# A change to a kernel

A Trainium2 kernel in Tile. Each change is traced through the code before it is run; then its result is given, and at the end why.

## The inputs

From the reference program:

~~~python
D_MODEL = 1024
BATCH = 1
SEQ = 1024
DEPTH = 1
CHUNK = 64
D_MIX = D_MODEL
D_POOL = D_MIX // 2
POOL_WINDOWS = (2, 4, 8, 16)
N_POOL_GROUPS = len(POOL_WINDOWS)
POOL_GROUP = D_POOL // N_POOL_GROUPS
D_SGU = D_MIX - D_POOL
SGU_HEADS = 4
SGU_HEAD_DIM = D_SGU // SGU_HEADS
SGU_BLOCK = 128
D_IN = D_POOL + 2 * D_SGU
PEER_HEADS = 8
N_KEYS = 128
N_EXPERTS = N_KEYS * N_KEYS
PEER_TOPK = 16
D_QUERY = 256
D_HALF = D_QUERY // 2
PEER_TOKEN_BLOCK = 128
EPS = 1e-6
kernel_name = "hybrid_pool_sgu_peer_block"
_drawn_inputs = setup_inputs
def setup_inputs(seed: int = 0) -> dict:
    key = jax.random.key(seed)
    ks = jax.random.split(key, 16)
    f32 = jnp.float32
    L, D = DEPTH, D_MODEL
    x = jax.random.normal(ks[0], (BATCH, SEQ, D), f32)
    norm1_g = 1.0 + 0.02 * jax.random.normal(ks[1], (L, D), f32)
    w_in = jax.random.normal(ks[2], (L, D, D_IN), f32) * D ** -0.5
    pool_w = jax.random.normal(ks[3], (L, N_POOL_GROUPS, POOL_GROUP, POOL_GROUP), f32) * POOL_GROUP ** -0.5
    pool_scale = 1.0 + 0.02 * jax.random.normal(ks[4], (L, D_POOL), f32)
    sgu_norm_g = 1.0 + 0.02 * jax.random.normal(ks[5], (L, D_SGU), f32)
    sgu_w = jax.random.normal(ks[6], (L, SGU_HEADS, SGU_BLOCK, SGU_BLOCK), f32) * SGU_BLOCK ** -0.5
    sgu_b = 1.0 + 0.02 * jax.random.normal(ks[7], (L, SGU_HEADS, SGU_BLOCK), f32)
    w_out = jax.random.normal(ks[8], (L, D_MIX, D), f32) * D_MIX ** -0.5
    norm2_g = 1.0 + 0.02 * jax.random.normal(ks[9], (L, D), f32)
    peer_wq = jax.random.normal(ks[10], (L, D, PEER_HEADS * D_QUERY), f32) * D ** -0.5
    peer_keys = jax.random.normal(ks[11], (L, 2, PEER_HEADS, N_KEYS, D_HALF), f32) * D_HALF ** -0.5
    peer_u = jax.random.normal(ks[12], (L, N_EXPERTS, D), f32) * D ** -0.5
    peer_v = jax.random.normal(ks[13], (L, N_EXPERTS, D), f32) * PEER_HEADS ** -0.5
    final_g = 1.0 + 0.02 * jax.random.normal(ks[14], (D,), f32)
    return {"x": x, "norm1_g": norm1_g, "w_in": w_in, "pool_w": pool_w,
            "pool_scale": pool_scale, "sgu_norm_g": sgu_norm_g, "sgu_w": sgu_w,
            "sgu_b": sgu_b, "w_out": w_out, "norm2_g": norm2_g, "peer_wq": peer_wq,
            "peer_keys": peer_keys, "peer_u": peer_u, "peer_v": peer_v,
            "final_g": final_g}
def setup_inputs(seed=0):
    import zlib
    import numpy as np
    out = dict(_drawn_inputs(seed))
    spreads = {}
    factors = {'pool_scale': 11.663,
     'sgu_norm_g': 17.765,
     'sgu_b': 16.108,
     'norm2_g': 9.971,
     'final_g': 8.182}
    for name, (base, spread) in spreads.items():
        noise = np.random.default_rng([zlib.crc32(name.encode()), seed]).standard_normal(out[name].shape)
        drawn = base * np.exp(spread * noise) if base else spread * noise
        out[name] = __import__('jax').numpy.asarray(drawn.astype(out[name].dtype))
    for name, factor in factors.items():
        out[name] = (out[name] * factor).astype(out[name].dtype)
    return out
~~~

## The kernel

This version passes the check below.

~~~python
from contextlib import ExitStack
import concourse.bass as bass
import concourse.tile as tile
from concourse import mybir
from concourse.masks import make_identity
from concourse._compat import with_exitstack
F32 = mybir.dt.float32
F32R = mybir.dt.float32r
BF16 = mybir.dt.bfloat16
I32 = mybir.dt.int32
U32 = mybir.dt.uint32
AF = mybir.ActivationFunctionType
ALU = mybir.AluOpType
AX = mybir.AxisListType
P = 128
S = 1024
D = 1024
NDC = D // P
HALF = 512
DP = 512
DS = 512
NG = 4
WINDOWS = (2, 4, 8, 16)
PH = 8
NK = 128
TK = 16
NLIST = 2 * PH
EPS = 1e-6
NEG = -3.0e38
WC = 256
CHUNKS = ((0, False), (256, False), (512, True), (768, True))
N = 256
NB = N // P
ND = sum(N for _, dense in CHUNKS if dense)
DBLK = ND // P
D0 = S - ND
GROUP = 4
TB = 4
GT = 32
GI = 4
G1, G2, G3 = 2, 1, 40
SLOW, FEW = 128, 3
EARLY = (((0,), ()), ((), (0,)))
LATE = (((1,), ()), ((2,), (1,)), ((3,), (2,)), ((), (3,)))
RUNS = ((0, 1, 16), (1, 7, 8), (8, 8, 1))
NC = sum(na * nb for _, na, nb in RUNS)
@with_exitstack
def hybrid_block(ctx: ExitStack, tc: tile.TileContext, t: dict, out: bass.AP):
    nc = tc.nc
    ctx.enter_context(nc.allow_non_contiguous_dma(reason="small per-channel vectors"))
    const = ctx.enter_context(tc.tile_pool(name="const", bufs=1))
    rt = ctx.enter_context(tc.tile_pool(name="rt", bufs=S // N))
    hp = ctx.enter_context(tc.tile_pool(name="hp", bufs=2))
    gat = ctx.enter_context(tc.tile_pool(name="gat", bufs=5))
    sp = ctx.enter_context(tc.tile_pool(name="sp", bufs=2))
    dram = ctx.enter_context(tc.tile_pool(name="dram", bufs=1, space=bass.MemoryType.DRAM))
    ps = ctx.enter_context(tc.tile_pool(name="ps", bufs=4, space=bass.MemoryType.PSUM))
    ps1 = ctx.enter_context(tc.tile_pool(name="ps1", bufs=1, space=bass.MemoryType.PSUM))
    ident = const.tile([P, P], F32, name="ident")
    make_identity(nc, ident)
    iota_a = const.tile([P, TK, PH], BF16, name="iota_a")
    nc.gpsimd.iota(iota_a, pattern=[[1, TK], [0, PH]], base=0, channel_multiplier=0,
                   allow_small_or_imprecise_dtypes=True)
    iota_k = const.tile([P, NK], F32, name="iota_k")
    nc.gpsimd.iota(iota_k, pattern=[[1, NK]], base=0, channel_multiplier=0,
                   allow_small_or_imprecise_dtypes=True)
    inv = const.tile([P, NG, TK], F32, name="inv")
    for g, w in enumerate(WINDOWS):
        for s in range(TK):
            nc.gpsimd.memset(inv[:, g, s:s + 1], 1.0 / min(s + 1, w))
    wz = []
    for i in range(2):
        z = const.tile([P, 4, 63], F32, name=f"wz{i}")
        nc.gpsimd.memset(z, 0.0)
        wz.append(z)
    def rows(ap, n):
        return bass.AP(tensor=ap.tensor, offset=ap.offset, ap=[[0, P], [1, n]])
    def vec(name, n):
        v = const.tile([P, n], F32, name=name)
        nc.sync.dma_start(v, t[name])
        return v
    g1 = vec("norm1_g", NDC)
    psc = vec("pool_scale", NG)
    sg = vec("sgu_norm_g", NG)
    ptail = const.tile([P, NG, TK], F32, name="ptail")
    g2row = const.tile([P, D], F32, name="g2row")
    xdh = const.tile([P, NDC, ND], F32R, name="xdh")
    xdl = const.tile([P, NDC, ND], F32R, name="xdl")
    hS = dram.tile([S, D], F32, name="hS")
    G = dram.tile([NK // GI, ND // GT, P, GI, GT], F32, name="G")
    def rsqrt(pool, dst, ssum, scale, n):
        v = pool.tile([P, 8], F32, name="rs_v")[:, :n]
        a = pool.tile([P, 8], F32, name="rs_a")[:, :n]
        b = pool.tile([P, 8], I32, name="rs_b")[:, :n]
        nc.vector.tensor_scalar(v, ssum, -0.5 * scale, -0.5 * EPS, op0=ALU.mult, op1=ALU.add)
        nc.vector.tensor_single_scalar(b, v.bitcast(I32), 1, op=ALU.logical_shift_right)
        nc.vector.tensor_scalar(dst.bitcast(I32), b, -1.0, float(0x5F3759DF + 0x40000000 - 0x00400000),
                                op0=ALU.mult, op1=ALU.add)
        for _ in range(3):
            nc.vector.tensor_mul(a, dst, dst)
            nc.vector.tensor_mul(a, a, v)
            nc.vector.scalar_tensor_tensor(dst, a, 1.5, dst, op0=ALU.add, op1=ALU.mult)
    def f32(r):
        return r.bitcast(F32)
    def split(hi, lo, src, by=None):
        nc.scalar.activation(hi, src, AF.Copy)
        if by is not None:
            by.tensor_sub(lo, src, f32(hi))
        else:
            nc.vector.scalar_tensor_tensor(lo, src, 1.0, f32(hi), op0=ALU.mult, op1=ALU.subtract)
    def mm3(dst, lhs, rhs, first=True, last=True):
        n = len(lhs)
        for c in range(n):
            (lh, ll), (rh, rl) = lhs[c], rhs[c]
            nc.tensor.matmul(dst, lh, rh, start=first and c == 0, stop=False)
            nc.tensor.matmul(dst, lh, rl, start=False, stop=False)
            nc.tensor.matmul(dst, ll, rh, start=False, stop=last and c == n - 1)
    routed = {}
    r2s = {}
    found = {}
    r2d = {}
    picked = {}
    turned = {}
    later = []
    def flush():
        todo = list(later)
        later.clear()
        for f in todo:
            f()
    def project(fr, name, col, xs, by_token, by):
        his, los = [], []
        for half in range(2):
            raw = fr.tile([P, 4, WC], F32, name="w_raw", bufs=2)
            nc.sync.dma_start(raw, t[name][half * HALF:(half + 1) * HALF, col:col + WC]
                              .rearrange("(c p) e -> p c e", p=P))
            hi = fr.tile([P, 4, WC], F32R, name="w_hi", bufs=3)
            lo = fr.tile([P, 4, WC], F32R, name="w_lo", bufs=3)
            split(hi, lo, raw, by)
            his.append(hi)
            los.append(lo)
        res = []
        for x in xs:
            dst = ps.tile([P, 2, N], F32, name="mm")
            for i in range(2):
                part = slice(i * P, (i + 1) * P)
                lhs, rhs = [], []
                for c in range(NDC):
                    hi, lo = his[c // 4][:, c % 4, :], los[c // 4][:, c % 4, :]
                    if by_token:
                        lhs.append((x[0][:, c, part], x[1][:, c, part]))
                        rhs.append((hi, lo))
                    else:
                        lhs.append((hi[:, part], lo[:, part]))
                        rhs.append((x[0][:, c, :], x[1][:, c, :]))
                mm3(dst[:, i, :], lhs, rhs)
            res.append(dst)
        flush()
        return res
    class Chunk:
        def __init__(self, fc, fr, tk, t0):
            self.fc, self.fr, self.tk, self.t0 = fc, fr, tk, t0
            o = t0 % ND
            self.a = xdh[:, :, o:o + N], xdl[:, :, o:o + N]
        def tmp(self, cols):
            return self.fr.tile([P, 2 * (TK + N)], F32, name="tmp", bufs=4)[:, :cols]
        def project(self, name, col, x, by_token):
            return project(self.fr, name, col, [x], by_token, nc.gpsimd if self.t0 else None)
        def mix(self):
            fc, fr, t0 = self.fc, self.fr, self.t0
            xh = fc.tile([P, NDC, N], F32R, name="xh")
            xl = fc.tile([P, NDC, N], F32R, name="xl")
            for c in range(0, NDC, 2):
                raw = self.tmp(2 * N).rearrange("p (c s) -> p c s", c=2)
                nc.sync.dma_start(raw, t["xT"][c * P:(c + 2) * P, t0:t0 + N].rearrange("(c p) s -> p c s", p=P))
                for i in range(2):
                    g = g1[:, c + i:c + i + 1]
                    nc.scalar.activation(xh[:, c + i, :], raw[:, i, :], AF.Copy, scale=g)
                    nc.vector.scalar_tensor_tensor(xl[:, c + i, :], raw[:, i, :], g, f32(xh[:, c + i, :]),
                                                   op0=ALU.mult, op1=ALU.subtract)
            x = (xh, xl)
            r1 = r1s[:, t0 // P:t0 // P + NB]
            rB = fc.tile([P, N], F32, name="rB")
            def spread():
                pr = ps.tile([P, 2, N], F32, name="mm")[:, 0, :]
                for k in range(NB):
                    nc.tensor.transpose(pr[:, k * P:(k + 1) * P], r1[:, k:k + 1].to_broadcast([P, P]), ident)
                nc.scalar.activation(rB, pr, AF.Copy)
            later.append(spread)
            rB2 = rB[:, None, :].to_broadcast([P, 2, N])
            ah, al = self.a
            vn = fc.tile([P, NB, DS], F32, name="vn")
            for q in range(2):
                pv, = self.project("w_in", DP + DS + q * WC, x, True)
                for k in range(NB):
                    nc.scalar.activation(vn[:, k, q * WC:(q + 1) * WC], pv[:, k, :], AF.Gelu_apprx_tanh,
                                         scale=r1[:, k:k + 1])
                yield
            mv = fr.tile([P, NB, 2], F32, name="mv")
            for k in range(NB):
                st = fr.tile([P, 6], F32, name="bn")
                nc.vector.bn_stats(st, vn[:, k, :])
                nc.vector.bn_aggr(mv[:, k, :], st)
            rv = fr.tile([P, NB], F32, name="rv")
            rsqrt(fr, rv, mv[:, :, 1], 1.0, NB)
            for k in range(NB):
                nc.vector.tensor_scalar(vn[:, k, :], vn[:, k, :], mv[:, k, 0:1], rv[:, k:k + 1],
                                        op0=ALU.subtract, op1=ALU.mult)
            L = TK
            for q in range(2):
                pz, = self.project("w_in", q * WC, x, False)
                z = self.tmp(2 * (L + N)).rearrange("p (e s) -> p e s", e=2)
                if t0 == 0:
                    nc.vector.memset(z[:, :, 0:L], 0.0)
                else:
                    nc.vector.tensor_copy(z[:, :, 0:L], ptail[:, 2 * q:2 * q + 2, :])
                nc.vector.tensor_mul(z[:, :, L:], pz, rB2)
                if t0 + N < S:
                    nc.vector.tensor_copy(ptail[:, 2 * q:2 * q + 2, :], z[:, :, N:N + L])
                ds = []
                for e in range(2):
                    g = 2 * q + e
                    win = WINDOWS[g]
                    cur = z[:, e]
                    k = 1
                    while k < win:
                        nxt = fc.tile([P, L + N], F32, name="sums", bufs=2)
                        lo = 2 * k - 1
                        nc.vector.tensor_add(nxt[:, lo:], cur[:, lo:], cur[:, lo - k:L + N - k])
                        cur = nxt
                        k *= 2
                    d = fc.tile([P, N], F32, name="d", bufs=3)
                    nc.vector.scalar_tensor_tensor(d, cur[:, L:], 1.0 / win, z[:, e, L:],
                                                   op0=ALU.mult, op1=ALU.subtract)
                    if t0 == 0:
                        nc.vector.tensor_mul(d[:, 0:TK], cur[:, L:L + TK], inv[:, g, :])
                        nc.vector.tensor_sub(d[:, 0:TK], d[:, 0:TK], z[:, e, L:L + TK])
                    ds.append((g, d))
                def pooled(ds=ds):
                    py = ps.tile([P, 2, N], F32, name="mm")
                    for e, (g, d) in enumerate(ds):
                        nc.tensor.matmul(py[:, e, :], pw[:, g, :], d, start=True, stop=True)
                    for e, (g, d) in enumerate(ds):
                        nc.scalar.activation(ah[:, g, :], py[:, e, :], AF.Copy, scale=psc[:, g:g + 1])
                        nc.vector.scalar_tensor_tensor(al[:, g, :], py[:, e, :], psc[:, g:g + 1], f32(ah[:, g, :]),
                                                       op0=ALU.mult, op1=ALU.subtract)
                later.append(pooled)
                yield
            for q in range(2):
                pu, = self.project("w_in", DP + q * WC, x, False)
                u = self.tmp(2 * N).rearrange("p (e s) -> p e s", e=2)
                nc.vector.tensor_mul(u, pu, rB2)
                nc.scalar.activation(u, u, AF.Gelu_apprx_tanh)
                def gated(q=q, u=u):
                    pg = ps.tile([P, 2, N], F32, name="mm")
                    gt = self.tmp(2 * N).rearrange("p (e s) -> p e s", e=2)
                    for e in range(2):
                        hd = 2 * q + e
                        for k in range(NB):
                            nc.tensor.matmul(pg[:, e, k * P:(k + 1) * P], vn[:, k, hd * P:(hd + 1) * P],
                                             wsT[:, hd, :], start=True, stop=True)
                        nc.vector.scalar_tensor_tensor(gt[:, e, :].rearrange("p (k i) -> p k i", i=P),
                                                       pg[:, e, :].rearrange("p (k i) -> p k i", i=P),
                                                       sg[:, hd:hd + 1],
                                                       sbrow[:, hd:hd + 1, :].to_broadcast([P, NB, P]),
                                                       op0=ALU.mult, op1=ALU.add)
                    nc.vector.tensor_mul(gt, u, gt)
                    split(ah[:, NG + 2 * q:NG + 2 * q + 2, :], al[:, NG + 2 * q:NG + 2 * q + 2, :], gt)
                later.append(gated)
                yield
        def stream(self, h):
            fr, t0 = self.fr, self.t0
            ah, al = self.a
            ss2 = fr.tile([P, NB], F32, name="ss2")
            for k in range(NB):
                sq = fr.tile([P, D], BF16, name="sq", bufs=1)
                nc.scalar.activation(sq, h[k], AF.Square, accum_out=ss2[:, k:k + 1])
                nc.sync.dma_start(hS[t0 + k * P:t0 + (k + 1) * P, :], h[k])
            for k in range(NB):
                nc.vector.tensor_mul(h[k], h[k], g2row)
                for q in range(2):
                    p = ps.tile([P, 4, P], F32, name="mm")
                    for c in range(4):
                        dc = 4 * q + c
                        nc.tensor.transpose(p[:, c, :], h[k][:, dc * P:(dc + 1) * P], ident)
                    dst = (slice(None), slice(4 * q, 4 * q + 4), slice(k * P, (k + 1) * P))
                    split(ah[dst], al[dst], p)
            self.r2 = rt.tile([P, NB], F32, name="r2")
            rsqrt(fr, self.r2, ss2, 1.0 / D, NB)
        def best(self, q, ks, qT):
            tk = self.tk
            pk = ps.tile([P, NB, 2, NK], F32, name="mm")
            for k in range(NB):
                top, tix = self.tops[k]
                for e in range(2):
                    nc.tensor.matmul(pk[:, k, e, :], qT[:, e, k * P:(k + 1) * P], ks[:, e, :],
                                     start=True, stop=True)
                sc = tk.tile([P, 2, NK], F32, name="sc", bufs=4)
                nc.scalar.activation(sc, pk[:, k], AF.Copy, scale=self.r2[:, k:k + 1])
                for e in range(2):
                    top16(tk, top[:, 2 * q + e, :], tix[:, 2 * q + e, :], sc[:, e, :], NK)
    def residual(chunks):
        flush()
        fc, fr = chunks[0].fc, chunks[0].fr
        hs = []
        for i, c in enumerate(chunks):
            h = [fr.tile([P, D], F32, name="h", bufs=NB) if i == 0 else
                 fc.tile([P, D], F32, name=f"h{k}", tag=("xh", "xl")[k]) for k in range(NB)]
            for k in range(NB):
                nc.sync.dma_start(h[k], t["x"][c.t0 + k * P:c.t0 + (k + 1) * P, :])
            hs.append(h)
        for q in range(4):
            po = project(fr, "w_out", q * WC, [c.a for c in chunks], True, nc.gpsimd if chunks[0].t0 else None)
            for h, p in zip(hs, po):
                for k in range(NB):
                    hq = h[k][:, q * WC:(q + 1) * WC]
                    nc.vector.tensor_add(hq, hq, p[:, k, :])
            yield
        for c, h in zip(chunks, hs):
            c.stream(h)
    def score(chunks):
        fr, tk = chunks[0].fr, chunks[0].tk
        for c in chunks:
            c.tops = []
            for k in range(NB):
                r2s[c.t0 // P + k] = c.r2[:, k:k + 1]
                top = tk.tile([P, NLIST, TK], F32, name="top", bufs=4)
                tix = tk.tile([P, NLIST, TK], U32, name="tix", bufs=4)
                c.tops.append((top, tix))
        for q in range(NLIST // 2):
            ks = fr.tile([P, 2, NK], F32, name="ks")
            nc.sync.dma_start(ks, t["keysT"][2 * q:2 * q + 2].rearrange("l e k -> e l k"))
            pq = project(fr, "wq", q * WC, [c.a for c in chunks], False, nc.gpsimd if chunks[0].t0 else None)
            for c, p in zip(chunks, pq):
                qT = c.tmp(2 * N).rearrange("p (e s) -> p e s", e=2)
                nc.scalar.activation(qT, p, AF.Copy)
                later.append(lambda c=c, q=q, ks=ks, qT=qT: c.best(q, ks, qT))
            yield
        for c in chunks:
            for k in range(NB):
                found[c.t0 // P + k] = c.tops[k]
    def top16(tk, vals, ids, src, n):
        rest = tk.tile([P, NK], F32, name="rest", bufs=2)[:, :n]
        nc.vector.max(vals[:, 0:8], src)
        nc.vector.max_index(ids[:, 0:8], vals[:, 0:8], src)
        nc.vector.match_replace(rest, vals[:, 0:8], src, NEG)
        nc.vector.max(vals[:, 8:16], rest)
        nc.vector.max_index(ids[:, 8:16], vals[:, 8:16], rest)
    def pick(tk, b):
        r2 = r2s[b]
        top, tix = found.pop(b)
        dense = b >= D0 // P
        if dense:
            r2d[b - D0 // P] = r2
        tv = top.rearrange("p (h q) k -> p h q k", q=2)
        lists = tk.tile([P, 2, TK, PH], BF16, name="lists", bufs=1)
        nc.vector.tensor_copy(lists, tix.rearrange("p (h q) k -> p q k h", q=2))
        cs = tk.tile([P, PH, NC], F32, name="cs", bufs=1)
        o = 0
        for a0, na, nb in RUNS:
            n = na * nb
            nc.vector.tensor_tensor(cs[:, :, o:o + n].rearrange("p h (a b) -> p h a b", b=nb),
                                    tv[:, :, 0, a0:a0 + na, None].to_broadcast([P, PH, na, nb]),
                                    tv[:, :, 1, None, 0:nb].to_broadcast([P, PH, na, nb]), op=ALU.add)
            o += n
        best = tk.tile([P, PH, TK], F32, name="best", bufs=1)
        pos = tk.tile([P, PH, TK], U32, name="pos", bufs=1)
        for hh in range(PH):
            top16(tk, best[:, hh, :], pos[:, hh, :], cs[:, hh, :], NC)
        gate = tk.tile([P, PH, TK], F32, name="gate", bufs=1)
        nc.vector.tensor_tensor(gate, best, best[:, :, 0:1].to_broadcast([P, PH, TK]), op=ALU.subtract)
        nc.scalar.activation(gate, gate, AF.Exp)
        den = tk.tile([P, PH], F32, name="den", bufs=1)
        nc.vector.reduce_sum(den, gate, axis=AX.X)
        nc.vector.reciprocal(den, den)
        gate_kh = (tk if dense else rt).tile([P, TK, PH], F32, name="gate_kh", bufs=2 if dense else S // P - DBLK)
        nc.vector.tensor_tensor(gate_kh, gate.rearrange("p h k -> p k h"),
                                den[:, None, :].to_broadcast([P, TK, PH]), op=ALU.mult)
        gate = gate_kh.rearrange("p k h -> p (k h)")
        def two(name, dt):
            return [tk.tile([P, TK, PH], dt, name=f"{name}{i}", bufs=2 if dt == F32 else 1) for i in range(2)]
        qi, ri = two("qr", U32)
        pos_kh = pos.rearrange("p h k -> p k h")
        nc.vector.tensor_single_scalar(qi, pos_kh, 3, op=ALU.logical_shift_right)
        nc.vector.tensor_single_scalar(ri, pos_kh, 7, op=ALU.bitwise_and)
        q, r = two("qrf", BF16)
        nc.vector.tensor_copy(q, qi)
        nc.vector.tensor_copy(r, ri)
        ab = two("ab", BF16)
        single = tk.tile([P, TK, PH], BF16, name="single", bufs=1)
        nc.vector.scalar_tensor_tensor(single, q, 9.0, r, op0=ALU.is_equal, op1=ALU.mult)
        nc.vector.tensor_scalar(ab[0], q, -1.0, 0.0, op0=ALU.add, op1=ALU.max)
        nc.vector.tensor_add(ab[0], ab[0], single)
        nc.vector.tensor_scalar(ab[1], q, 1.0, 8.0, op0=ALU.is_equal, op1=ALU.mult)
        nc.vector.tensor_add(ab[1], ab[1], r)
        nc.vector.tensor_sub(ab[1], ab[1], single)
        keys = two("key", F32)
        for i in range(2):
            eq = tk.tile([P, TK, TK, PH], BF16, name="eq", tag="eq", bufs=1)
            nc.vector.tensor_tensor(eq, iota_a[:, :, None, :].to_broadcast([P, TK, TK, PH]),
                                    ab[i][:, None].to_broadcast([P, TK, TK, PH]), op=ALU.is_equal)
            nc.vector.tensor_tensor(eq, eq, lists[:, i, :, None, :].to_broadcast([P, TK, TK, PH]), op=ALU.mult)
            for m in (8, 4, 2):
                nc.vector.tensor_add(eq[:, 0:m], eq[:, 0:m], eq[:, m:2 * m])
            nc.vector.tensor_add(keys[i], eq[:, 0], eq[:, 1])
        i1, i2 = [x.rearrange("p k h -> p (k h)") for x in keys]
        if dense:
            picked[b] = (i1, i2, gate)
        else:
            nc.vector.scalar_tensor_tensor(i1, i1, float(NK), i2, op0=ALU.mult, op1=ALU.add)
            idx = rt.tile([P, P], U32, name="idx", bufs=S // P - DBLK)
            nc.vector.tensor_copy(idx, i1)
            picked[b] = (i1,)
            routed[b] = (r2, gate, idx)
    def turn(rd, b):
        dense = b >= D0 // P
        res = []
        for src, name in zip(picked.pop(b), ("i1T", "i2T", "gateT")):
            p = ps.tile([P, HALF], F32, name="mm")[:, :P]
            nc.tensor.transpose(p, src, ident)
            d = rd.tile([P, P], F32, name=name, bufs=DBLK) if dense else rt.tile([P, P], U32, name="idxT", bufs=S // P - DBLK)
            nc.vector.tensor_copy(d, p)
            res.append(d)
        turned[b] = tuple(res)
    count = [0]
    def gather(table, ids):
        few = count[0] < SLOW or count[0] % 5 < FEW
        rowt = gat.tile([P, D], F32, name="rowt", bufs=FEW) if few else gat.tile([P, D], F32, name="rows", bufs=5 - FEW)
        count[0] += 1
        nc.gpsimd.indirect_dma_start(out=rowt, out_offset=None, in_=t[table],
                                     in_offset=bass.IndirectOffsetOnAxis(ap=ids, axis=0))
        return rowt
    def sparse_u(b):
        r2, gate, idx = routed[b]
        act = sp.tile([P, P], F32, name="act")
        h = hp.tile([P, D], F32, name="h")
        nc.sync.dma_start(h, hS[b * P:(b + 1) * P, :])
        xp = ps1.tile([P, D], F32, name="xp")
        nc.vector.scalar_tensor_tensor(xp, h, r2, g2row, op0=ALU.mult, op1=ALU.mult)
        for j in range(P):
            r = gather("peer_u", idx[:, j:j + 1])
            junk = sp.tile([P, D], BF16, name="junk", bufs=1)
            nc.vector.scalar_tensor_tensor(junk, r, 1.0, xp, op0=ALU.mult, op1=ALU.mult,
                                           accum_out=act[:, j:j + 1])
            yield
        w = sp.tile([P, P], F32, name="w")
        nc.scalar.activation(w, act, AF.Gelu_apprx_tanh)
        nc.vector.tensor_mul(w, w, gate)
        pw_ = ps1.tile([P, D], F32, name="xp")[:, :P]
        nc.tensor.transpose(pw_, w, ident)
        wT = sp.tile([P, P], F32, name="wT")
        nc.vector.tensor_copy(wT, pw_)
        routed[b] = wT
    def sparse_v(b):
        wT = routed[b]
        idxT, = turned[b]
        po = ps1.tile([P, D], F32, name="po")
        wg = wT.rearrange("p (g j) -> p g j", j=32)
        for j in range(32):
            z = wz[j % 2]
            nc.scalar.activation(z[:, :, 31:32], wg[:, :, j:j + 1], AF.Copy)
            for g in range(4):
                r = gather("peer_v", idxT[:, g * 32 + j:g * 32 + j + 1])
                for q in range(2):
                    nc.tensor.matmul(po[g * 32:(g + 1) * 32, q * HALF:(q + 1) * HALF],
                                     z[:, g, 31 - j:63 - j], r[:, q * HALF:(q + 1) * HALF],
                                     start=j == 0, stop=j == 31)
                yield
        y = hp.tile([P, D], F32, name="h")
        nc.sync.dma_start(y, hS[b * P:(b + 1) * P, :])
        nc.vector.tensor_add(y, y, po)
        finish(b, y)
    def finish(b, y):
        ss = sp.tile([P, 1], F32, name="ss3")
        sq = sp.tile([P, D], BF16, name="junk", bufs=1)
        nc.scalar.activation(sq, y, AF.Square, accum_out=ss)
        r3 = sp.tile([P, 1], F32, name="r3")
        rsqrt(sp, r3, ss, 1.0 / D, 1)
        fg = hp.tile([P, D], F32, name="h")
        nc.sync.dma_start(fg, rows(t["final_g"], D))
        nc.vector.scalar_tensor_tensor(y, y, r3, fg, op0=ALU.mult, op1=ALU.mult)
        nc.sync.dma_start(out[b * P:(b + 1) * P, :], y)
    d0 = D0 // P
    def gates_dense(gp, b):
        i1T, i2T, gT = turned[b]
        for part in range(P // GT):
            kb = (b - d0) * (P // GT) + part
            gs = gp.tile([P, NK, GT], F32, name="gs", bufs=2)
            for t0 in range(0, GT, TB):
                a = gp.tile([P, TB, NK], F32, name="oh1", bufs=2)
                c = gp.tile([P, TB, NK], F32, name="oh2", bufs=2)
                tok = part * GT + t0
                for o, iT in ((a, i1T), (c, i2T)):
                    nc.vector.tensor_tensor(o, iota_k[:, None, :].to_broadcast([P, TB, NK]),
                                            iT[:, tok:tok + TB, None].to_broadcast([P, TB, NK]), op=ALU.is_equal)
                p = ps.tile([P, TB, NK], F32, name="mm")
                for i in range(TB):
                    nc.scalar.activation(c[:, i, :], c[:, i, :], AF.Copy, scale=gT[:, tok + i:tok + i + 1])
                    nc.tensor.matmul(p[:, i, :], a[:, i, :], c[:, i, :], start=True, stop=True)
                nc.scalar.activation(gs[:, :, t0:t0 + TB].rearrange("p k i -> p i k"), p, AF.Copy)
                yield
            nc.sync.dma_start(G[:, kb].rearrange("a i b t -> i a (b t)"),
                              gs.rearrange("i (a b) t -> i a (b t)", b=GI))
    def scale(tk):
        both = tk.tile([P, 2, ND], F32, name="both", tag="eq", bufs=1)
        r2B, x = both[:, 0, :], both[:, 1, :]
        p = ps.tile([P, HALF], F32, name="mm")[:, :ND]
        for k in range(DBLK):
            nc.tensor.transpose(p[:, k * P:(k + 1) * P], r2d[k].to_broadcast([P, P]), ident)
        nc.scalar.activation(r2B, p, AF.Copy)
        for c in range(NDC):
            nc.gpsimd.tensor_add(x, f32(xdh[:, c, :]), f32(xdl[:, c, :]))
            nc.gpsimd.tensor_mul(x, x, r2B)
            split(xdh[:, c, :], xdl[:, c, :], x, nc.gpsimd)
    def dense():
        v_rows = t["peer_v"].rearrange("(a b) d -> b a d", b=NK)
        xd = [(xdh[:, c, :], xdl[:, c, :]) for c in range(NDC)]
        with (tc.tile_pool(name="da", bufs=2, reuse_waits="tile") as da,
              tc.tile_pool(name="dp", bufs=2, reuse_waits="tile") as dp):
            hD = []
            for k in range(DBLK):
                hk = da.tile([P, D], F32, name=f"hD{k}", bufs=1)
                nc.sync.dma_start(hk, hS[D0 + k * P:D0 + (k + 1) * P, :])
                hD.append(hk)
            def down(grp):
                for k in range(DBLK):
                    for q in range(2):
                        p = ps.tile([P, HALF], F32, name="mm")
                        mm3(p, [(wh[:, k * P:(k + 1) * P], wl[:, k * P:(k + 1) * P]) for wh, wl, _, _ in grp],
                            [(vh[:, q * HALF:(q + 1) * HALF], vl[:, q * HALF:(q + 1) * HALF])
                             for _, _, vh, vl in grp])
                        hq = hD[k][:, q * HALF:(q + 1) * HALF]
                        nc.vector.tensor_add(hq, hq, p)
            grp = []
            for c in range(NK):
                raw = dp.tile([P, NDC, P], F32, name="raw", bufs=3)
                nc.sync.dma_start(raw, t["uT"][c])
                uh = dp.tile([P, NDC, P], F32R, name="uh")
                ul = dp.tile([P, NDC, P], F32R, name="ul")
                split(uh, ul, raw)
                raw = dp.tile([P, D], F32, name="raw", bufs=3)
                nc.sync.dma_start(raw, v_rows[c])
                vh = dp.tile([P, D], F32R, name="vh", bufs=GROUP + 1)
                vl = dp.tile([P, D], F32R, name="vl", bufs=GROUP + 1)
                split(vh, vl, raw)
                if c % GI == 0:
                    gc = da.tile([P, ND // GT, GI, GT], F32, name="gc")
                    nc.sync.dma_start(gc.rearrange("i k b t -> i k (b t)"),
                                      G[c // GI].rearrange("k i b t -> i k (b t)"))
                p = ps.tile([P, HALF], F32, name="mm")[:, :ND]
                mm3(p, [(uh[:, i, :], ul[:, i, :]) for i in range(NDC)], xd)
                a = dp.tile([P, ND], F32, name="a", bufs=4)
                nc.scalar.activation(a, p, AF.Gelu_apprx_tanh)
                nc.vector.tensor_mul(a.rearrange("i (k t) -> i k t", t=GT), a.rearrange("i (k t) -> i k t", t=GT), gc[:, :, c % GI, :])
                wh = da.tile([P, ND], F32R, name="wh", bufs=GROUP + 1)
                wl = da.tile([P, ND], F32R, name="wl", bufs=GROUP + 1)
                split(wh, wl, a)
                grp.append((wh, wl, vh, vl))
                if len(grp) == GROUP:
                    down(grp)
                    grp = []
                yield c
            if grp:
                down(grp)
            for k in range(DBLK):
                finish(d0 + k, hD[k])
    def sparse(phases):
        for us, vs in phases:
            parts = [sparse_u(b) for b in us] + [sparse_v(b) for b in vs]
            while parts:
                for p in list(parts):
                    if next(p, True):
                        parts.remove(p)
                    else:
                        yield
    with tc.tile_pool(name="rd", bufs=DBLK) as rd, tc.tile_pool(name="tk", bufs=1) as tk:
        with tc.tile_pool(name="fr", bufs=2) as fr:
            fcs = ExitStack()
            fc = fcs.enter_context(tc.tile_pool(name="fc", bufs=1, side="right"))
            pw = fc.tile([P, NG, P], F32, name="pw")
            wsT = fc.tile([P, NG, P], F32, name="wsT")
            sbrow = fc.tile([P, NG, P], F32, name="sbrow")
            def consts():
                nc.sync.dma_start(wsT, t["sgu_wT"])
                nc.vector.memset(wsT[P // 2:P, :, 0:P // 2], 0.0)
                nc.sync.dma_start(sbrow.rearrange("p g i -> p (g i)"), rows(t["sgu_b"], NG * P))
                nc.sync.dma_start(pw, t["pool_w"].rearrange("g c d -> c g d"))
                nc.sync.dma_start(g2row, rows(t["norm2_g"], D))
            consts()
            r1s = const.tile([P, S // P], F32, name="r1s")
            ss1 = const.tile([P, S // P], F32, name="ss1")
            def stats(lo, hi):
                for b in range(lo, hi):
                    xk = fr.tile([P, D], F32, name="h", bufs=NB)
                    nc.sync.dma_start(xk, t["x"][b * P:(b + 1) * P, :])
                    sq = fr.tile([P, D], BF16, name="sq", bufs=1)
                    nc.scalar.activation(sq, xk, AF.Square, accum_out=ss1[:, b:b + 1])
                rsqrt(fr, r1s[:, lo:hi], ss1[:, lo:hi], 1.0 / D, hi - lo)
            def chain(*gens):
                for g in gens:
                    yield from g
            def chosen(*blocks):
                for b in blocks:
                    pick(tk, b)
                    yield
                yield
                for b in blocks:
                    turn(rd, b)
                    yield
            def turned_late(*blocks):
                for i in range(3):
                    yield
                for b in blocks:
                    turn(rd, b)
                    yield
            def weave(main, n, *sides):
                for i in range(n):
                    next(main, None)
                    for s, first, steps, over in sides:
                        for _ in range(steps * min(max(i + 1 - first, 0), over) // over
                                       - steps * min(max(i - first, 0), over) // over):
                            next(s, None)
                for s, _, steps, _ in ((main, 0, 0, 0), *sides):
                    if steps != G3:
                        for _ in s:
                            pass
            cs = [Chunk(fc, fr, tk, t0) for t0, _ in CHUNKS]
            stats(0, NB)
            first = cs[0].mix()
            next(first)
            stats(NB, S // P)
            weave(first, 6)
            def through(*chunks):
                return chain(residual(chunks), score(chunks))
            weave(through(cs[0]), 12)
            flush()
            pick(tk, 0)
            pick(tk, 1)
            weave(cs[1].mix(), 6)
            weave(cs[2].mix(), 6, (turned_late(0, 1), 0, 5, 6))
            weave(through(cs[1], cs[2]), 12)
            flush()
            weave(cs[3].mix(), 6, (chosen(4, 5, 2, 3), 0, 9, 6))
            flush()
            fcs.close()
            gps = ExitStack()
            gp = gps.enter_context(tc.tile_pool(name="gp", bufs=1, side="right", reuse_waits="tile"))
            def gates(*blocks):
                return chain(*(gates_dense(gp, b) for b in blocks))
            g45 = gates(4, 5)
            weave(through(cs[3]), 12, (g45, G2, G3, 12 - G2))
            flush()
            for b in (6, 7):
                pick(tk, b)
                for _ in range(G1):
                    next(g45, None)
            for _ in g45:
                pass
            turn(rd, 6)
            turn(rd, 7)
            scale(tk)
            for _ in gates(6, 7):
                pass
        gps.close()
    for _ in sparse(EARLY):
        pass
    gathered = sparse(LATE)
    steps = P * sum(len(us) + len(vs) for us, vs in LATE)
    done = 0
    for c in dense():
        while done * NK < (c + 1) * steps:
            next(gathered, None)
            done += 1
    for _ in gathered:
        pass
def kernel(x, norm1_g, w_in, pool_w, pool_scale, sgu_norm_g, sgu_w, sgu_b, w_out, norm2_g,
           peer_wq, peer_keys, peer_u, peer_v, final_g):
    import numpy as np
    import concourse.bacc as bacc
    from concourse.bass_utils import run_bass_kernel_spmd
    c = np.ascontiguousarray
    x2 = np.asarray(x)[0]
    arrays = {
        "x": c(x2),
        "xT": c(x2.T),
        "norm1_g": c(np.asarray(norm1_g)[0].reshape(NDC, P).T),
        "w_in": c(np.asarray(w_in)[0]),
        "pool_w": c(np.asarray(pool_w)[0]),
        "pool_scale": c(np.asarray(pool_scale)[0].reshape(NG, P).T),
        "sgu_norm_g": c(np.asarray(sgu_norm_g)[0].reshape(NG, P).T),
        "sgu_wT": c(np.asarray(sgu_w)[0].transpose(2, 0, 1)),
        "sgu_b": c(np.asarray(sgu_b)[0]),
        "w_out": c(np.asarray(w_out)[0]),
        "norm2_g": c(np.asarray(norm2_g)[0]),
        "wq": c(np.asarray(peer_wq)[0]),
        "keysT": c(np.asarray(peer_keys)[0].transpose(1, 0, 3, 2).reshape(NLIST, P, NK)),
        "peer_u": c(np.asarray(peer_u)[0]),
        "uT": c(np.asarray(peer_u)[0].reshape(NK, NK, NDC, P).transpose(1, 3, 2, 0)),
        "peer_v": c(np.asarray(peer_v)[0]),
        "final_g": c(np.asarray(final_g)),
    }
    nc = bacc.Bacc("TRN2", target_bir_lowering=False, num_devices=1)
    t = {k: nc.dram_tensor(k, a.shape, F32, kind="ExternalInput").ap() for k, a in arrays.items()}
    out = nc.dram_tensor("out", (S, D), F32, kind="ExternalOutput").ap()
    with tile.TileContext(nc, schedule_with_timeline_sim=True) as tc:
        hybrid_block(tc, t, out)
    r = run_bass_kernel_spmd(nc, [arrays], core_ids=[0])
    return r.results[0]["out"].reshape(1, S, D)
~~~

## The check

Each version is built for the chip and then run in the instruction-level simulator with its race detector on. The run must end, and the outputs must be finite and agree with the reference within bounds. A version can fail by a data race, a semaphore race, a deadlock, NaN or inf, wrong values, a read of memory that it has not written, or a refusal by the build. The simulator fills memory that was never written with NaN and refuses most reads of bytes that still belong to an earlier tile. Tile gives a tile its slot at its first write; tiles of one tag take their slots in the order in which the code first writes them, while other ready work may be reordered; a deadlock over slots is found when the kernel is built.

## Change 1, to the kernel above

~~~diff
--- before.py
+++ after.py
@@ -38,7 +38,7 @@
 TB = 4
 GT = 32
 GI = 4
-G1, G2, G3 = 2, 1, 40
+G1, G2, G3 = 2, 4, 24
 SLOW, FEW = 128, 3
 EARLY = (((0,), ()), ((), (0,)))
 LATE = (((1,), ()), ((2,), (1,)), ((3,), (2,)), ((), (3,)))
@@ -602,13 +602,7 @@
                 for b in blocks:
                     pick(tk, b)
                     yield
-                yield
-                for b in blocks:
-                    turn(rd, b)
-                    yield
             def turned_late(*blocks):
-                for i in range(3):
-                    yield
                 for b in blocks:
                     turn(rd, b)
                     yield
@@ -636,10 +630,10 @@
             pick(tk, 0)
             pick(tk, 1)
             weave(cs[1].mix(), 6)
-            weave(cs[2].mix(), 6, (turned_late(0, 1), 0, 5, 6))
+            weave(cs[2].mix(), 6, (turned_late(0, 1), 3, 2, 3))
             weave(through(cs[1], cs[2]), 12)
             flush()
-            weave(cs[3].mix(), 6, (chosen(4, 5, 2, 3), 0, 9, 6))
+            weave(cs[3].mix(), 6, (chosen(4, 5), 0, 2, 2))
             flush()
             fcs.close()
             gps = ExitStack()
@@ -647,9 +641,9 @@
             def gates(*blocks):
                 return chain(*(gates_dense(gp, b) for b in blocks))
             g45 = gates(4, 5)
-            weave(through(cs[3]), 12, (g45, G2, G3, 12 - G2))
+            weave(through(cs[3]), 12, (turned_late(4, 5), 0, 2, G2), (g45, G2, G3, 12 - G2))
             flush()
-            for b in (6, 7):
+            for b in (2, 3, 6, 7):
                 pick(tk, b)
                 for _ in range(G1):
                     next(g45, None)
@@ -658,6 +652,8 @@
             turn(rd, 6)
             turn(rd, 7)
             scale(tk)
+            turn(rd, 2)
+            turn(rd, 3)
             for _ in gates(6, 7):
                 pass
         gps.close()
~~~

### Trace

1. The hunks, in diff order.
   - Constants: `G2` 1 to 4 and `G3` 40 to 24. These set when and how far `g45` advances inside `through(cs[3])`.
   - `chosen`: loses its idle yield and its turns. It now only picks.
   - `turned_late`: loses three idle yields.
   - `weave(cs[2].mix(), ...)`: the side for blocks 0 and 1 becomes first 3, steps 2, over 3.
   - `weave(cs[3].mix(), ...)`: `chosen(4, 5)` only, steps 2, over 2.
   - `weave(through(cs[3]), ...)`: gains `turned_late(4, 5), 0, 2, G2`.
   - Pick loop: (6, 7) becomes (2, 3, 6, 7).
   - After `scale(tk)`: `turn(rd, 2)` and `turn(rd, 3)` are added.
   - Tags touched include `top`, `tix`, `key0`, `key1`, `gate_kh`, `idx`, `idxT`, `eq`, and PSUM `mm`. No shape or index expression changes.

2. Blocks 0 and 1. The side count is `2 * min(max(i-2,0),3) // 3` less its predecessor. At i=3 it is 0, at i=4 it is 1, at i=5 it is 1. Each `next` runs one `turn`, so block 0 is turned at i=4 and block 1 at i=5. `picked[0]` and `picked[1]` exist from the two direct picks. Both `key0` slots (`bufs=2 if dt == F32`) are released by these transposes before blocks 4 and 5 write `key0`.

3. Blocks 4 and 5. With steps 2 over 2, `pick(4)` comes at i=0 and `pick(5)` at i=1 of the mix of `cs[3]`. `found[4]` and `found[5]` were filled when the score of `cs[1], cs[2]` was drained. In `through(cs[3])`, with G2=4, the counts are 0, 1, 0, 1 for i=0..3: `turn(4)` at i=1, `turn(5)` at i=3.

4. Does `g45` read `turned[4]` before it exists? Its first trip is at i=4, since first is 4. `i1T, i2T, gT = turned[b]` then finds the entry, and `turned[5]` was also set at i=3. Over 8 trips 24 steps give 3 per trip. One block has 4 parts of 8 groups, 32 yields, so `g45` holds 64. The pick loop takes 4 times G1=2, which is 8, and `for _ in g45` takes the remaining 32. The drain test `steps != G3` skips only `g45` (24); the turning side has steps 2 and is drained. No Python key is missing.

5. Is there room for `top` and `tix`, both with `bufs=4`? When score of `cs[3]` writes blocks 6 and 7, blocks 2 and 3 are still unpicked. Blocks 4 and 5 were picked, so their two slots are free. Live tiles are 2, 3, 6 and 7: exactly four. The slots come from a free pool, so this holds without waiting on `pick(2)`. Even if the tiles of 6 had to wait, `pick(2)` reads only finished lists and could run ahead.

6. `key0`, trip by trip through the late part. `keys = two("key", F32)` makes `key0` and `key1`, two slots each.
   - `turn(4)` and `turn(5)` have read both `key0` tiles, so both slots are free.
   - `pick(2)`: `key0` takes the first slot. `scalar_tensor_tensor(i1, i1, float(NK), i2, ...)` writes the index into the same tile, and `picked[b] = (i1,)` keeps it. `key1` is finished here.
   - `pick(3)`: `key0` takes the second slot, kept the same way.
   - `pick(6)`: `nc.vector.tensor_add(keys[i], eq[:, 0], eq[:, 1])` with i=0 is the first write of a third `key0` tile. Who frees a slot?

7. The last reader of block 2's `key0` is `nc.tensor.transpose(p, src, ident)` in `turn(rd, 2)`. The copy into `idx` is not the last reader. That turn is now traced after `turn(rd, 6)`, `turn(rd, 7)` and `scale(tk)`. Block 3's `key0` is likewise held until `turn(rd, 3)`. So `pick(6)` waits for a transpose traced later.

8. Later tracing alone is no fault, because ready work may be moved forward. The version before did this as well: `chosen(4, 5, 2, 3)` traced `pick(2)` before `turn(4)`, and the turn of block 4 depended on nothing that waited on block 2. Can `turn(2)` be moved forward here in the same way?

9. `turn` begins with `p = ps.tile([P, HALF], F32, name="mm")[:, :P]`, and its transpose is the first write of that `mm` tile. Tiles of one tag are first written in code order. In the code the `mm` tiles run: the rest of `g45`, three for `turn(6)`, three for `turn(7)`, one in `scale`, one for `turn(2)`, one for `turn(3)`. So `turn(2)`'s transpose cannot precede the first transpose of `turn(6)`, however many of the four `mm` slots are empty.

10. The first transpose of `turn(6)` has `src` = i1 of block 6, which is the `key0` tile of `pick(6)`. This closes a loop:
    - `key0` of block 6 waits for the release of `key0` of block 2 or 3;
    - that release waits for the transpose of `turn(2)` or `turn(3)`;
    - that transpose's `mm` tile must come after the `mm` tile of `turn(6)`;
    - the `turn(6)` transpose waits for `key0` of block 6.
    No schedule breaks it. There is no other reader that could free a `key0` slot, and `two` gives `key0` exactly 2 buffers.

11. A second loop passes through `eq`, `bufs=1`. `pick(6)` with i=0 holds `eq` until `keys[0]` is written, so the `eq` tiles of i=1 and of `pick(7)`, and `both` in `scale` under the same tag, all queue behind it. `scale`'s transpose comes before `turn(2)` in `mm` order and is behind `turn(6)` too.

12. Remaining tags. Dense `gate_kh` has 2 slots: 4 and 5 were freed by their turns, and 6 and 7 take them. Non-dense `gate_kh` and `idx` in `rt` have 4 slots for blocks 0 to 3. `idxT` has 4 and is written in order 0, 1, 2, 3. `i1T`, `i2T`, `gateT` have DBLK=4 for blocks 4 to 7. `scale` reads `r2d[0..3]`, set by the picks of 4, 5, 6 and 7. `sparse_v(2)` reads `turned[2]` long after. None of these fails by itself.

13. Weighing: the trip counts, dictionary keys and the `top` slots hold. The `key0` cycle is certain on every order and is met while the kernel is being built, before any value is computed. Moving `turn(2)` and `turn(3)` behind `turn(6)`, with both `key0` slots held by blocks 2 and 3, should make the scheduler report a deadlock over slots.

Verdict before the run: it deadlocks (chance of passing: 3 in 100).

### Result

The version deadlocked.

~~~text
DeadlockException: Deadlock detected!
Tile lists_7660 (needed by I-7661, InstTensorCopy from kernel.py::356) is waiting for a slot of tag 'lists' (without tag= or offset=, a tile's tag is its name) of pool 'tk' (bufs=1); all of that tag's slots are held by lists_7535.
Tile eq_7625 (needed by I-7626, InstTensorTensor from kernel.py::399) is waiting for a slot of tag 'eq' (without tag= or offset=, a tile's tag is its name) of pool 'tk' (bufs=1); all of that tag's slots are held by eq_7618.
Tile key0_7616 (needed by I-7624, InstTensorTensor from kernel.py::404) is waiting for a slot of tag 'key0' (without tag= or offset=, a tile's tag is its name) of pool 'tk' (bufs=2); all of that tag's slots are held by key0_7358, key0_7488.
Tile ab1_7733 (needed by I-7738, InstTensorScalarPtr from kernel.py::393) is waiting for a slot of tag 'ab1' (without tag= or offset=, a tile's tag is its name) of pool 'tk' (bufs=1); all of that tag's slots are held by ab1_7608.
Tile h_24944 (needed by I-24945, InstDMACopy from kernel.py::479) is waiting for a slot of tag 'h' (without tag= or offset=, a tile's tag is its name) of pool 'hp' (bufs=2); all of that tag's slots are held by h_22492, h_22514.
If the tiles on a line above must be live at the same time, raise bufs= for their tag or give some of them another tag.
  line 700, in kernel: with tile.TileContext(nc, schedule_with_timeline_sim=True) as tc:
~~~

## Trying a fix

Steps 6 to 10 found this fault. The message shows it: key0_7616, block 6's, waits while key0_7358 and key0_7488, those of blocks 2 and 3, hold both slots. The repair must place `turn(rd, 2)` and `turn(rd, 3)` ahead of `turn(rd, 6)` in `mm` order.

~~~diff
--- before.py
+++ after.py
@@ -650,9 +650,9 @@
             for _ in g45:
                 pass
+            turn(rd, 2)
+            turn(rd, 3)
             turn(rd, 6)
             turn(rd, 7)
             scale(tk)
-            turn(rd, 2)
-            turn(rd, 3)
             for _ in gates(6, 7):
                 pass
~~~

The `mm` tiles of blocks 2 and 3 now follow only those of `g45`, which need nothing from `pick(6)`. Both transposes can therefore be moved forward and free the two `key0` slots, as the turns of blocks 4 and 5 did in the passing version. The `idxT` order stays 0, 1, 2, 3, and no buffer is added. The remaining risk is a second wait, over `top` or `eq`, that the first deadlock hid; the counts in the trace speak against it. Chance of passing: 92 in 100.

The patched version passed the check.

The pass confirms that turning blocks 2 and 3 first removes the deadlock; the patched version was not run on a chip. It cures the fault and keeps the late picks, giving up only those two turns' place behind `scale(tk)`. "follow only those of `g45`" is false: the `mm` tiles of `through(cs[3])` also come first, and need nothing from `pick(6)`. "The repair must place" is too strong: more `key0` buffers are another place to mend, not run.

## Why change 1 failed

The rule that decides the case is the check's own: tiles of one tag are first written in code order. A reader that would free a slot can be moved forward only if its own first write need not follow one that waits for that slot. The `mm` link is not in the message; it follows from the code.

Before the change, `chosen(4, 5, 2, 3)` was protected: the turns of 4 and 5 depended on neither block 2 nor block 3.

On a chip. The build stops while the instructions are being ordered, so no program exists and nothing reaches a chip.

The trace in hindsight. The forecast was right, and by the real cause. Steps 7, 9 and 10 decided it: a late last reader, `mm` order, then the closed loop. Recounted and true: block 0 and 1 turns at i=4 and i=5; turns of 4 and 5 at i=1 and i=3; `g45` 64 = 24 + 8 + 32; four live `top` tiles.

Step 11's loop closes in `turn(rd, 6)`: its second transpose reads block 6's `key1`, which needs the `eq` tile of i=1, and stood before `turn(2)` in `mm` order. The transpose in `scale` reads only `r2d` and `ident` and needs no `eq` slot; the copy into `r2B` after it does. The message's `eq` line alone shows only the queue. The patched version puts both turns ahead of `turn(rd, 6)` and of `scale(tk)`, so it breaks both loops.

Step 5's fallback holds only in part. All of `pick(2)` could not run ahead, since its `rest` tiles in `top16` come after those of the score of blocks 6 and 7. But its reads of `top` and `tix`, the copy into `lists` and the adds into `cs`, need no `rest` tile, so block 2's slots could be freed. Those of block 3 could not, since `lists` and `cs` have one slot each. The four `top` slots make the fallback unneeded.

To carry over. When a change delays the last reader of a tile, count the slots of its tag against the tiles written before that reader. Then check whether the reader's own first write must, by tag order, follow one that needs such a slot.
